# A change to a kernel

A Trainium2 kernel in raw Bass. Each change is traced through the code before it is run; then its result is given, and at the end why.

## The inputs

From the reference program:

~~~python
D_MODEL = 1024
BATCH = 1
SEQ = 256
DEPTH = 2
HEAD_DIM = 64
ATTN_SCALE = HEAD_DIM ** -0.5
ROPE_THETA = 10000.0
Q_BLOCK = 128
NEG_INF = -1e30
NORM_EPS = 1e-6
A_HEADS = D_MODEL // (4 * HEAD_DIM)
A_KV_HEADS = max(1, A_HEADS // 2)
A_WINDOW = 128
B_HEADS = D_MODEL // (4 * HEAD_DIM)
B_KV_HEADS = 1
CMP_STRIDE = 16
CMP_LEN = 2 * CMP_STRIDE
CMP_HIDDEN = 4 * HEAD_DIM
SLC_LEN = 64
SLC_TOPK = 16
NSA_WINDOW = 512
SLC_FORCED_SCORE = 1e9
C_HEAD_DIM = 128
C_HEADS = D_MODEL // (2 * C_HEAD_DIM)
CONV_WIDTH = 4
GDN_CHUNK = 64
D_FF_RAW = -(-8 * D_MODEL // 3)
D_FF = -(-D_FF_RAW // 256) * 256
A_Q = A_HEADS * HEAD_DIM
A_KV = A_KV_HEADS * HEAD_DIM
B_Q = B_HEADS * HEAD_DIM
B_KV = B_KV_HEADS * HEAD_DIM
B_GATES = 3 * B_HEADS
C_QK = C_HEADS * C_HEAD_DIM
MIX_WIDTH = A_Q + B_Q + C_QK
IN_SPLITS = (A_Q, A_KV, A_KV, B_Q, B_KV, B_KV, B_KV, B_KV, B_KV, B_KV, B_GATES, 3 * C_QK, C_QK, C_HEADS, C_HEADS)
IN_WIDTH = sum(IN_SPLITS)
N_HEADS = 16
A_HEADS_2 = 8
def setup_inputs(seed=0):
    out = dict(first_inputs(seed))
    for name, value in second_inputs(seed + 1).items():
        if name != "x":
            out[name + "_2"] = value
    return out
def setup_inputs(seed=0):
    import zlib
    import numpy as np
    out = dict(_drawn_inputs(seed))
    spreads = {}
    factors = {'attn_sinks': 5.828,
     'cmp_pe_k': 8.0,
     'cmp_pe_v': 3.861,
     'idx_k_norm_2': 3.211,
     'ffn_norm_2': 2.752,
     'conv_b_2': 2.769,
     'final_norm_2': 2.835}
    for name, (base, spread) in spreads.items():
        noise = np.random.default_rng([zlib.crc32(name.encode()), seed]).standard_normal(out[name].shape)
        drawn = base * np.exp(spread * noise) if base else spread * noise
        out[name] = jnp.asarray(drawn.astype(out[name].dtype))
    for name, factor in factors.items():
        out[name] = (out[name] * factor).astype(out[name].dtype)
    return out
~~~

## The kernel

This version passes the check below. Parts that the changes do not touch are left out, as marked.

~~~python
import concourse.bass as bass
from concourse import mybir
from contextlib import ExitStack
F32 = mybir.dt.float32
F32R = mybir.dt.float32r
ALU = mybir.AluOpType
ACT = mybir.ActivationFunctionType
AX = mybir.AxisListType
P = 128
S = 256
QT = S // P
D = 1024
KT = D // P
# ... lines 14 to 18 left out
CH = 512
# ... lines 20 to 23 left out
ADA_FIRST = 2 * D // CH
# ... lines 25 to 32 left out
NCH = QT * GH
NORM_AHEAD = 3
DEPTH = 3
LEVELS = 7
# ... lines 37 to 47 left out
CN = dict(ones=(0, 128), final1=(128, 8), final2=(136, 8), knorm=(144, 1), eps=(145, 1), cos=(146, 256), sin=(402, 256),
          ident=(658, 128), rot=(786, 128), halves=(914, 128), upper=(1042, 128), strict=(1170, 128), levels=(1298, 896),
# ... lines 50 to 54 left out
        self.eng, self.sem, self.n = eng, sem, 0
# ... lines 56 to 63 left out
def hybrid_then_mixture(nc, xT, c, vec1, vec2, consts, dist, table, ada, w_mix, w_tok, w_cmp, w_out, w_gu, w_dn,
# ... lines 65 to 86 left out
                ada_chunks(1)
        count["tile"] = ph["t0"] + len(ph["tile_event"])
        ph["u1"] = len(halves)
    def ada_chunks(n):
        for _ in range(n):
            if late_ada(len(ada_at)):
                ada_at.extend([None] * (2 + ADA_FIRST))
            ada_at.append(count["chunk"])
            chunk_end.append(("sums", len(ada_at)))
            count["chunk"] += 1
# ... lines 97 to 103 stand in the diff
        phase(f"in{l}", ["columns"] * 5 + ["tokens"], ada_after=IN_ADA)
        phase(f"tok{l}", ["rows"], KT * TOKW // 2)
        phase(f"cmp{l}", ["compress"] * 2)
        ada_chunks(4)
        phase(f"out{l}", OUT)
        phase(f"gu{l}", UP)
        phase(f"dn{l}", DOWN, FT * P // 2)
    phase("even", ["columns", "columns", "tokens"] * 2 + ["columns"] * 2)
    phase("tail", ["tail"], KT * TAILW // 2)
    phase("o0", OUT)
# ... lines 114 to 127 left out
    with ctx:
        def sb(name, shape):
            return ctx.enter_context(nc.sbuf_tensor(name, shape, F32))
        def sem(name):
            return ctx.enter_context(nc.semaphore(name))
# ... lines 133 to 146 left out
        mod = sb("mod", [P, L1, 48])
        gain = sb("gain", [P, L1, 2, KT])
# ... lines 149 to 200 left out
        MT = view(21056, NCH, P)
        QKT = view(1024, NCH, P)
        MbT = view(13312, 2, NCH, P)
# ... lines 204 to 237 left out
        def const(name):
            at, n = CN[name]
            return cn[:, at:at + n]
        ident = const("ident")
        upper = const("upper")
        def over(ap, n):
            return ap.rearrange("p (a m) -> p a m", a=1).to_broadcast([ap.shape[0], n, ap.shape[1]])
# ... lines 245 to 286 left out
        probs_ready = sem("probs_ready")
        trans_ready = sem("trans_ready")
        pt_ready = sem("pt_ready")
        pv_done = sem("pv_done")
        o_evac = sem("o_evac")
        gt_ready = sem("gt_ready")
        gt_copied = sem("gt_copied")
        g_arg = sem("g_arg")
        g_fun = sem("g_fun")
        g_ready = sem("g_ready")
# ... lines 297 to 303 stand in the diff
        dx_ready = sem("dx_ready")
        x_upd = sem("x_upd")
        u_ready = sem("u_ready")
        u_copied = sem("u_copied")
        state_ready = sem("state_ready")
        state_copied = sem("state_copied")
        ws_ready = sem("ws_ready")
        vnew_ready = sem("vnew_ready")
        o_ready = sem("o_ready")
        z_scaled = sem("z_scaled")
# ... lines 314 to 341 left out
        def hybrid_units(l):
            us = []
            for qt in range(QT):
                qs, w = slice(qt * P, qt * P + P), P * (qt + 1)
                rows = [(0, LO), (1, LO), (0, HI), (1, HI)]
                us.append(dict(
                    q=[rot[r, t, qs] for t, r in rows], k=[rot[r, 2, 0:w] for _, r in rows], w=w,
                    bias=over(const("causal0") if qt == 0 else const("band1"), NG), sink=vec(l, "sink"),
# ... lines 350 to 353 left out
            for qt in range(QT):
                qs, w = slice(qt * P, qt * P + P), P * (qt + 1)
                causal = over(const("causal0") if qt == 0 else const("causal1"), NG)
                cm = const("cmp_mask")[:, qt * N_CMP:(qt + 1) * N_CMP]
                cval = const("cmp_valid")[:, qt * N_CMP:(qt + 1) * N_CMP]
                gates = [small[:, 16 * qt + NG * b:16 * qt + NG * b + NG] for b in range(3)]
                us.append(dict(
                    q=[raw[r, 3 + t, qs] for t, r in heads], k=[kcT[r, :] for _, r in heads], w=N_CMP,
                    bias=over(cm, NG), valid=over(cval, NG), sink=None, gate=gates[0],
# ... lines 363 to 374 left out
        def biased_units(q0, k0, v0, groups, bset, g0, sel):
            us = []
            for g in range(groups):
                for qt in range(QT):
# ... lines 379 to 381 left out
                    us.append(dict(
# ... lines 383 to 385 left out
                        sel=over(selm[:, qt, 0:w], NG) if sel else None,
# ... lines 387 to 403 left out
        def _(sp):
# ... lines 405 to 424 left out
                else:
                    done = min(SLOTS, chunks)
                for j in range(done, chunks):
                    load(n0 + j, src[j], size)
            full = KT * CH
            def load_ada(m):
                load(ada_at[m], ada[m], full)
            for l in range(L1):
                if l == 0:
# ... lines 434 to 443 stand in the diff
                    load(at, w_mix[l][j], full)
                    if l == j == 0:
                        for dst, src in ((cn[:, CN_FIRST:CNW], consts[:, CN_FIRST:CNW]),
                                         (v1[:, :, V1_FIRST:V1W], vec1[:, :, V1_FIRST:V1W])):
                            sp.dma_start(dst, src).then_inc(consts_in, 16)
                    if j in IN_ADA:
                        load_ada(m + IN_ADA.index(j))
                load(phases[f"tok{l}"]["n0"], w_tok[l], KT * TOKW)
                load_phase(f"cmp{l}", w_cmp[l], 0, full)
                for j in range(2, 6):
                    load_ada(m + j)
# ... lines 455 to 484 left out
        def _(pe):
# ... lines 486 to 530 left out
            def columns_chunk(name, nn, j, src, first=None, after=None):
                for part in range(2):
                    u = phases[name]["u0"] + 2 * nn + part
# ... lines 534 to 545 left out
            def tokens_chunk(name, nn, j):
                for part in range(2):
                    u = phases[name]["u0"] + 2 * nn + part
# ... lines 549 to 557 left out
            def norm_sums(n):
                for k in range(KT):
                    if k % 2 == 0:
                        pe.wait_ge(sq_ready, 4 * n + k // 2 + 1)
                    last = nc.tensor.matmul(bank[:, 7, 0:S], const("ones"), h[:, k, :],
                                            start=(k == 0), stop=(k == KT - 1))
                last.then_inc(ssq_ready, 1)
            def modulations(m0, m1):
                for m in range(m0, m1):
                    pe.wait_ge(acc_ready, m + 1)
                    for t in range(4):
                        at = MOD_COL + 4 * m + t
                        sums_m = acc[:, m % 2, :] if ada_at[m] is not None else late_sums
                        last = nc.tensor.matmul(bank[:, 7, at:at + 1], sums_m[:, t * P:t * P + P],
                                                const("ones")[:, 0:1], start=True, stop=True)
                    last.then_inc(mod_ready, 1)
            def attention(name, m_next=None):
# ... lines 575 to 606 left out
                for u in range(u0, u1):
                    if m_next and u == u0 + 2:
                        modulations(m_next, m_next + 1)
# ... lines 610 to 632 left out
            def delta_net(l, m_next):
# ... lines 634 to 649 left out
                for lv in range(LEVELS):
                    if lv == 3:
                        modulations(m_next, m_next + 1)
                    pe.wait_ge(mb_ready, l * LEVELS + lv + 1)
                    for half in range(2):
                        if lv:
                            pe.wait_ge(x_upd, l * 2 * LEVELS + 2 * (lv - 1) + half + 1)
                        for i in range(4):
                            ch = 4 * half + i
                            last = nc.tensor.matmul(bank[:, half, i * P:i * P + P], MbT[:, lv % 2, ch, :],
                                                    X[:, ch, :] if lv else ident, start=True, stop=True)
                        last.then_inc(t1_ready, 1)
                    for half in range(2 if lv else 0):
                        pe.wait_ge(t1_copied, l * 2 * (LEVELS - 1) + 2 * (lv - 1) + half + 1)
                        for i in range(4):
                            ch = 4 * half + i
                            if lv < LEVELS - 1:
# ... lines 667 to 671 left out
                pe.wait_ge(x_upd, (l + 1) * 2 * LEVELS)
# ... lines 673 to 696 left out
                modulations(m_next + 1, m_next + 2)
# ... lines 698 to 700 left out
            def projection(name, done):
                pe.wait_ge(mix_ready, done)
                for nn in range(2):
                    columns_chunk(name, nn, 4 * nn, (hi_T, mix_lo))
            def up(name, first, m_next=None):
# ... lines 706 to 723 left out
                for j in range(SLOTS * turns, 11):
                    if m_next:
                        modulations(m_next + j - SLOTS * turns, m_next + j - SLOTS * turns + 1)
                    one(j, u0 + 2 * j + 1, t0 + 4 * j - 3)
            def down(name, done):
                ph = phases[name]
                for j in range(KT):
                    if name == "dn0" and j in NEXT_ADA:
# ... lines 732 to 734 left out
                        modulations(m, m + 1)
# ... lines 736 to 754 left out
            modulations(0, ADA_FIRST)
            n = 0
            for l in range(L1):
# ... lines 758 to 761 left out
                ph = phases[f"in{l}"]
                m = ADA_L * l + ADA_FIRST
                def rotate(j):
                    if 8 <= j < 14:
                        t = j - 8
                        pe.wait_ge(gemm_freed, ph["t0"] + t + 1)
                        if t >= 2:
                            pe.wait_ge(rope_done, 7 * l + t - 1)
                        nc.tensor.matmul(bank[:, 4 + t % 2, 0:S], const("rot"), raw[:, t, :], start=True, stop=True)\
                            .then_inc(rot_ready, 1)
# ... lines 772 to 781 stand in the diff
                for part in range(2):
                    u = phases[f"tok{l}"]["u0"] + part
                    half_in(u)
                    for qt in range(QT):
                        last = token_tile(bank[:, (22 + qt) % 4, 0:TOKW], split_half(u, TOKW), 0, TOKW, (hi_T, h_lo), qt,
# ... lines 787 to 792 stand in the diff
                for kv in range(2):
                    nn = phases[f"cmp{l}"]["n0"] + kv
                    chunk_in(nn)
                    w = ring[:, nn % SLOTS, :].rearrange("p (k n) -> p k n", k=CMP_PAIRS)
                    for ht in range(2):
                        at = (2 * kv + ht) * 16
                        for k in range(CMP_PAIRS):
                            last = nc.tensor.matmul(bank[:, 7, at:at + N_CMP], w[:, k, ht * P:ht * P + P],
                                                    xpe[:, kv, k, :], start=(k == 0), stop=(k == CMP_PAIRS - 1))
                    last.then_inc(gemm_ready, 1)
# ... lines 803 to 814 left out
                modulations(m + 2, m + 3)
# ... lines 816 to 827 left out
            for l, name in enumerate(("even", "odd")):
                norm_sums(n)
                j = 0
                for nn, kind in enumerate(phases[name]["kinds"]):
                    if kind == "tokens":
                        tokens_chunk(name, nn, j)
                        j += 2
                    else:
                        columns_chunk(name, nn, j, (hi_T, h_lo), norm_end[n] - KT)
                        j += 4
                if l == 0:
# ... lines 839 to 851 left out
                    nc.tensor.matmul(bank[:, 7, 0:S], const("halves"), tmp[:, 0, :], start=True, stop=True)\
# ... lines 853 to 877 left out
        def _(act):
            ch = Chain(act, act_chain)
            def norm_squares(n):
# ... lines 881 to 885 left out
                        for u in ahead if j < 3 else ahead[:-1]:
                            high(u)
                        act.wait_ge(gemm_freed, ph["t0"] + 2 * j + 2)
                    elif n:
                        act.wait_ge(x_ready, 2 * j + 2)
                    nc.scalar.activation(h[:, 2 * j:2 * j + 2, :], x[:, 2 * j:2 * j + 2, :], ACT.Square)\
                        .then_inc(sq_ready, 1)
                act.wait_ge(ssq_ready, n + 1)
                nc.scalar.activation(std[:, :], bank[:, 7, 0:S], ACT.Sqrt, bias=const("eps"), scale=1.0 / D)\
# ... lines 895 to 904 stand in the diff
                    else:
                        ins = nc.scalar.activation(hi_T[:, k, :], h[:, k, :], ACT.Identity, bias=shift[:, k:k + 1])
                    ins.then_inc(h_hi_ready, 1)
            def high(u, turn=None, late_now=False):
                if u >= len(halves) or (u in late and not late_now):
                    return
                n, part, size, _ = halves[u]
                slot, arrived = n % SLOTS, 16 * (n // SLOTS + 1)
                if part == 0:
# ... lines 914 to 965 left out
            def decays(l):
                act.wait_ge(g_arg, 4 * l + 3)
                nc.scalar.activation(small[:, 128:144], small[:, 128:144], ACT.Sqrt, bias=const("eps")).then_inc(g_fun, 1)
                act.wait_ge(g_arg, 4 * l + 4)
                nc.scalar.activation(Dm, Dm, ACT.Exp)
                nc.scalar.activation(small[:, 112:112 + NCH], small[:, 104:104 + NCH], ACT.Exp)
                nc.scalar.activation(small[:, 120:120 + NCH], small[:, 120:120 + NCH], ACT.Exp).then_inc(g_fun, 1)
            def delta_net(l):
                act.wait_ge(o_evac, evacs_before(stages[f"hybrid{l}"][1]))
                nc.scalar.activation(hi_T[:, 0:4, :], mix[:, 0:4, :], ACT.Copy).then_inc(mix_hi_ready, 1)
                for cc in range(2):
                    group(l, 6 + cc, kbqT[:, GH * cc:GH * cc + GH, 0, :])
                for cc in range(2):
                    group(l, 8 + cc, knT[:, GH * cc:GH * cc + GH, :])
# ... lines 980 to 986 stand in the diff
                        act.wait_ge(t1_ready, l * 2 * LEVELS + 2 * lv + half + 1)
                        nc.scalar.activation(T1[:, 4 * half:4 * half + 4, :],
                                             bank[:, half, :].rearrange("p (a n) -> p a n", a=4), ACT.Copy)\
                            .then_inc(t1_copied, 1)
                late_high(l, 2, AHEAD)
                act.wait_ge(u_ready, l + 1)
                for half in range(2):
                    nc.scalar.activation(U[:, 4 * half:4 * half + 4, :],
                                         bank[:, half, :].rearrange("p (a n) -> p a n", a=4), ACT.Copy)
# ... lines 996 to 999 left out
                for cc in range(2):
# ... lines 1001 to 1007 left out
                    nc.scalar.activation(small[:, at], small[:, 144 + GH * cc:148 + GH * cc], ACT.Sqrt,
                                         bias=const("eps"), scale=1.0 / GD).then_inc(o_std, 1)
# ... lines 1010 to 1024 left out
            for a in range(2):
                nc.scalar.activation(tab_rows[:, a, :], bank[0:16, a, 0:BIAS_W], ACT.Copy).then_inc(tab_copied, 1)
            act.wait_ge(tab_copied, 2)
            act.dma_start(bias_dram.rearrange("a h d -> h a d"), tab_rows[:, :, :]).then_inc(tab_out, 16)
            act.wait_ge(first_in, 16 * 3)
            norm_squares(0)
            n = 0
            for l in range(L1):
                if l:
                    norm_squares(n)
# ... lines 1035 to 1044 stand in the diff
                    for j in (2 * i, 2 * i + 1):
                        take(name, j, raw[:, j, :] if j < 8 else conv_in[:, j - 8, 3:3 + S], bank[:, j % 4, 0:S])
                    high(u0 + i + AHEAD)
                    if l == 0 and i == 7:
                        act.wait_ge(consts_in, 16 * 2)
                    if i in (7, 9):
                        conv_silu(l, (i - 7) // 2)
                high(u0 + 10 + AHEAD)
                for qt in range(QT):
                    take(name, 20 + qt, z[:, qt, :], bank[:, qt, :], ACT.Silu)
# ... lines 1055 to 1058 left out
                for qt in range(QT):
                    nc.scalar.activation(small[:, 16 * qt:16 * qt + 12], tokp[:, qt, GATES:GATES + 12], ACT.Exp, scale=-1.0)
                    last = nc.scalar.activation(small[:, 16 * qt + 12:16 * qt + 16], tokp[:, qt, B_COL:B_COL + 4],
                                                ACT.Exp, scale=-1.0)
# ... lines 1063 to 1075 left out
                norm_high(n + 1, mod[:, l, 24:32])
# ... lines 1077 to 1097 left out
            for l, name in enumerate(("even", "odd")):
                norm_squares(n)
                norm_high(n)
# ... lines 1101 to 1103 left out
                for nn, kind in enumerate(phases[name]["kinds"]):
                    if kind == "tokens":
                        half = 0 if nn in (2, 4) else 1
                        high(u0 + 2 * nn + AHEAD)
# ... lines 1108 to 1110 left out
                        high(u0 + 2 * nn + 1 + AHEAD)
                    else:
                        for part in range(2):
# ... lines 1114 to 1117 left out
                            high(u0 + 2 * nn + part + AHEAD)
                if l == 0:
# ... lines 1120 to 1127 left out
                    nc.scalar.activation(std[:, :], bank[:, 7, 0:S], ACT.Sqrt, bias=const("eps"), scale=1.0 / HD)\
                        .then_inc(ki_std, 1)
                    for i in range(QT * 4):
# ... lines 1131 to 1134 left out
                        nc.scalar.activation(
                            rel[:, i % 2, :, 0:w],
                            bank[:, 2 * (i % 2):2 * (i % 2) + 2, :].rearrange("p b (s n) -> p (b s) n", s=2)[:, :, 0:w],
                            ACT.Relu, scale=HD ** -0.5).then_inc(ix_relu, 1)
# ... lines 1139 to 1144 left out
                norm_high(n + 1)
# ... lines 1146 to 1148 left out
                def value_chunk(j, turn=None):
# ... lines 1150 to 1155 left out
                    for b in range(2):
                        act.wait_ge(gemm_ready, step + ph["e0"] + 4 * j + 2 * b + 2)
                        act.wait_ge(act_ready, products)
                        for half in range(2):
                            at = 4 * j + 2 * b + half if turn is None else turn * (4 * SLOTS) + 4 * j + 2 * b + half
                            at = slice(at, at + 1) if turn is None else bass.ds(at, 1)
                            last = nc.scalar.activation(cv[:, b, half, :], bank[:, 2 * b + half, 0:S], ACT.Identity,
                                                        bias=cb[:, at], scale=cw[:, 2, at])
# ... lines 1164 to 1177 left out
        def _(dve):
            V = nc.vector
            ch = Chain(dve, dve_chain)
            def rms(n):
                dve.wait_ge(std_ready, n + 1)
                ch(V.reciprocal(rstd[:, :], std[:, :]))
            def normalise_tile(k, scale, out, sig):
                V.scalar_tensor_tensor(out=out[:, k, :], in0=x[:, k, :], scalar=scale[:, k:k + 1], in1=rstd[:, :],
                                       op0=ALU.mult, op1=ALU.mult).then_inc(sig, 1)
            def normalise_into(n, scale, out, sig):
# ... lines 1188 to 1200 stand in the diff
                        ins = V.tensor_tensor(h_lo[:, k, :], h[:, k, :], hi_T[:, k, :].bitcast(F32), ALU.subtract)
                    else:
                        ins = V.scalar_tensor_tensor(out=h_lo[:, k, :], in0=h[:, k, :], scalar=shift[:, k:k + 1],
                                                     in1=hi_T[:, k, :].bitcast(F32), op0=ALU.add, op1=ALU.subtract)
                    ins.then_inc(h_ready, 1)
                    if k + NORM_AHEAD < KT:
                        normalise_tile(k + NORM_AHEAD, scale, h, hn_ready)
                if norm_input[n]:
                    low(phases[norm_input[n]]["u1"] - 1 + AHEAD)
            def low(u, turn=None):
                if u >= len(halves) or u in late:
                    return
                n, part, size, _ = halves[u]
                at = slice(part * size, (part + 1) * size)
                dve.wait_ge(w_hi_ready, u + 1 if turn is None else turn * (2 * SLOTS) + u + 1)
                V.tensor_tensor(w_lo[:, n % SLOTS, at], ring[:, n % SLOTS, at], w_hi[:, u % AHEAD, 0:size].bitcast(F32),
                                ALU.subtract).then_inc(w_lo_ready, 1)
# ... lines 1218 to 1226 left out
            def attention(name, steps=()):
                u0, u1 = stages[name]
                def logits(u):
# ... lines 1230 to 1235 left out
                    ch(V.scalar_tensor_tensor(out=out, in0=s_ps, scalar=SCALE, in1=U["bias"], op0=ALU.mult, op1=ALU.add))
# ... lines 1237 to 1239 left out
                    if U["sink"] is not None:
                        ch(red)
                        ch(V.scalar_tensor_tensor(out=negm[:, b, :], in0=U["sink"], scalar=-1.0, in1=negm[:, b, :],
                                                  op0=ALU.mult, op1=ALU.min))
                        red = V.tensor_tensor(esink[:, b, :], U["sink"], negm[:, b, :], ALU.add)
                    red.then_inc(logits_done, 1)
                def recip(u):
# ... lines 1247 to 1251 left out
                    if U["gate"] is not None:
                        ch(r)
                        r = V.tensor_tensor(rec[:, b, :], rec[:, b, :], U["gate"], ALU.mult)
# ... lines 1255 to 1281 left out
            def softplus(l):
                ch(V.tensor_tensor(ga3, tokp[:, :, A_COL:A_COL + 4], over(vec(l, "dt"), QT), ALU.add))
                ch(V.tensor_scalar(relu, ga, 0.0, None, ALU.max))
                ch(V.scalar_tensor_tensor(out=small[:, 80:88], in0=ga, scalar=-1.0, in1=ga, op0=ALU.mult, op1=ALU.min))
# ... lines 1286 to 1292 left out
                ch(V.scalar_tensor_tensor(out=g.rearrange("p (c h) -> p c h", c=QT),
                                          in0=relu.rearrange("p (c h) -> p c h", c=QT), scalar=-1.0, in1=over(ea, QT),
                                          op0=ALU.mult, op1=ALU.mult))
                V.tensor_copy(gB, along(g, P)).then_inc(g_ready, 1)
                dve.wait_ge(gt_copied, 13 * l + 4)
                for qk in range(2):
                    ch(V.tensor_tensor(sq_tok, tok[:, qk], tok[:, qk], ALU.mult))
# ... lines 1300 to 1316 left out
            def operands(l):
                def step0():
                    dve.wait_ge(g_fun, 4 * l + 3)
                    ch(V.reciprocal(rqk, rqk))
                    ch(V.tensor_scalar(rqk[:, 0:NCH], rqk[:, 0:NCH], GD ** -0.5, None, ALU.mult))
                    dve.wait_ge(gt_copied, 13 * l + 6)
                    ch(V.tensor_tensor(qn, tok[:, 0], along(rqk[:, 0:NCH], GD), ALU.mult))
                def step1():
                    ch(V.tensor_tensor(kn, tok[:, 1], along(rqk[:, NCH:2 * NCH], GD), ALU.mult))
                def step2():
                    ch(V.tensor_tensor(vb, tok[:, 2], along(beta, GD), ALU.mult))
                def step3():
                    ch(V.tensor_tensor(kb, kn, along(beta, GD), ALU.mult))
                def step4():
                    dve.wait_ge(g_fun, 4 * l + 4)
                    ch(V.tensor_tensor(Dm, Dm, over(upper, NCH), ALU.mult))
                def step5():
                    ch(V.tensor_tensor(kbg, kb[:, GH:NCH], along(eg[:, GH:NCH], GD), ALU.mult))
                    ch(V.tensor_tensor(kd, kn[:, 0:GH], along(ekd[:, 0:GH], GD), ALU.mult))
                def step6():
                    V.tensor_tensor(qd, qn[:, GH:NCH], along(eg[:, GH:NCH], GD), ALU.mult).then_inc(scaled, 1)
                    dve.wait_ge(scaled, l + 1)
                return [step0, step1, step2, step3, step4, step5, step6]
            def delta_net(l, m_next):
                mix_low(3 * l + 1, slice(0, 4), slice(0, S))
                weigh(m_next)
                for b in range(4):
                    dve.wait_ge(kq_ready, 4 * l + b + 1)
                    ps = bank[:, KQ_BANKS[b], :].rearrange("p (i a n) -> p i a n", i=2, a=2)
# ... lines 1346 to 1352 stand in the diff
                        if lv == 0:
                            dve.wait_ge(mb_ready, l * LEVELS + 1)
                            dve.wait_ge(t1_ready, l * 2 * LEVELS + half + 1)
                            ps = bank[:, half, :].rearrange("p (a n) -> p a n", a=4)
                            V.tensor_tensor(X[:, hs], over(ident, 4), ps, ALU.subtract)
                            V.tensor_tensor(XT[:, hs], over(ident, 4), MbT[:, 0, hs], ALU.subtract).then_inc(x_upd, 1)
                        else:
                            dve.wait_ge(dx_ready, l * 2 * (LEVELS - 1) + 2 * (lv - 1) + half + 1)
                            if lv < LEVELS - 1:
                                ps = bank[:, 2 + half, :].rearrange("p (a n) -> p a n", a=4)
# ... lines 1363 to 1365 left out
                weigh(m_next + 1)
# ... lines 1367 to 1371 left out
                for cc in range(2):
# ... lines 1373 to 1375 left out
                    for i in range(GH):
                        last = V.scalar_tensor_tensor(
                            out=o_n[:, GH * cc + i, :], in0=bank[:, 4 + 2 * cc, i * P:i * P + P],
                            scalar=small[:, 152 + GH * cc + i:153 + GH * cc + i],
                            in1=z[:, cc, i * GD:i * GD + GD], op0=ALU.mult, op1=ALU.mult)
# ... lines 1381 to 1386 left out
            def residual(name, gate):
                ph = phases[name]
                each = 2 if ph["kinds"][0] == "down" else 1
                for k in range(KT):
                    if name == "dn0" and k in NEXT_ADA[:-1]:
                        weigh(ADA_L + 1 + NEXT_ADA.index(k))
                    if name == "dn0" and k == KT - 1:
                        dve.wait_ge(mod_ready, ADA_L + ADA_FIRST)
                        modulation(1, 0, ADA_FIRST)
# ... lines 1396 to 1401 left out
                    else:
                        ins = V.scalar_tensor_tensor(out=x[:, k, :], in0=ps, scalar=gate[:, k:k + 1], in1=x[:, k, :],
                                                     op0=ALU.mult, op1=ALU.add)
                    ins.then_inc(gemm_freed, 1)
                    used = range(ph["u0"] + 2 * k, ph["u0"] + 2 * k + 2) if each == 2 else [ph["u0"] + k // 2] * (k % 2)
                    for u in used:
                        if u < ph["u1"] - 1:
                            low(u + AHEAD)
            def weigh(m):
                at = ada_at[m]
                if at is None:
                    dve.wait_ge(late_in, 16 * (ada_alone.index(m) + 1))
                    dve.wait_ge(mod_ready, m)
                    w, out = ada_late, late_sums
                else:
                    dve.wait_ge(slot_in[at % SLOTS], 16 * (at // SLOTS + 1))
                    if m >= 2:
                        dve.wait_ge(mod_ready, m - 1)
                    w, out = ring[:, at % SLOTS, :].rearrange("p (k n) -> p k n", k=KT), acc[:, m % 2, :]
                ch(V.tensor_scalar(out, w[:, 0, :], c_silu[:, 0:1], None, ALU.mult))
                for k in range(1, KT):
                    ins = V.scalar_tensor_tensor(out=out, in0=w[:, k, :], scalar=c_silu[:, k:k + 1], in1=out,
                                                 op0=ALU.mult, op1=ALU.add)
                    if k < KT - 1:
                        ch(ins)
                ins.then_inc(acc_ready, 1)
            def highest(qt):
                w = P * (qt + 1)
                mask = const("causal0") if qt == 0 else const("causal1")
# ... lines 1431 to 1434 left out
                ch(V.tensor_scalar(selm[:, qt, 0:w], work[:, 0, 0:w], -2e38, NEG, ALU.is_gt, ALU.mult))
            def modulation(l, m0, m1, read=None):
                at = MOD_COL + 4 * ADA_L * l
                ins = V.tensor_tensor(mod[:, l, 4 * m0:4 * m1], bank[:, 7, at + 4 * m0:at + 4 * m1],
# ... lines 1439 to 1444 left out
            def norm_gain(l, part):
                return V.scalar_tensor_tensor(out=gain[:, l, part, :], in0=mod[:, l, 24 * part + 8:24 * part + 16],
                                              scalar=1.0, in1=vec(l, ("norm_mix", "norm_ffn")[part]),
                                              op0=ALU.add, op1=ALU.mult)
            V.memset(conv_in[:, :, 0:3], 0.0).then_inc(act_ready, 1)
            dve.wait_ge(act_ready, 1)
            dve.wait_ge(c_ready, 1)
            for m in range(ADA_FIRST):
                if m == 2:
                    rms(0)
                weigh(m)
            n = 0
            for l in range(L1):
                if l:
# ... lines 1459 to 1478 stand in the diff
                    ch(V.tensor_tensor(tmp[:, 1, :], bank[:, 4 + t % 2, 0:S], const("sin"), ALU.mult))
                    V.tensor_tensor(rot[:, t, :], tmp[:, 0, :], tmp[:, 1, :], ALU.add).then_inc(rope_done, 1)
# ... lines 1481 to 1486 stand in the diff
                        base = raw[rows, 6 + kv, :].rearrange("p (n q a) -> p a q n", q=8, a=2)[:, two]
                        for hf in range(2):
                            last = V.tensor_tensor(
                                xpe[rows, kv, 8 * hf:8 * hf + 8, :], base[:, :, hf:hf + N_CMP],
                                along(vec(l, pe_name)[rows, 8 * hf:8 * hf + 8], N_CMP), ALU.add)
                    last.then_inc(xpe_ready, 1)
                cw = vec(l, "conv").rearrange("p (j t) -> p j t", j=4)
                for part in range(3):
                    dve.wait_ge(gemm_freed, t0 + 8 + 4 * part + 4)
                    for tap in range(4):
                        if tap:
                            ch.wait()
                        for t in range(4 * part, 4 * part + 4):
                            src, wt = conv_in[:, t, tap:tap + S], cw[:, tap, t:t + 1]
                            if tap == 0:
                                ins = V.tensor_scalar(conv[:, t, :], src, wt, None, ALU.mult)
                            else:
                                ins = V.scalar_tensor_tensor(out=conv[:, t, :], in0=src, scalar=wt, in1=conv[:, t, :],
                                                             op0=ALU.mult, op1=ALU.add)
# ... lines 1506 to 1513 left out
                weigh(m + 2)
                decays(l)
                weigh(m + 3)
# ... lines 1517 to 1519 left out
                modulation(l, ADA_FIRST, ADA_L - 2)
                ch(norm_gain(l, 1))
                dve.wait_ge(w_lo_ready, phases[f"out{l}"]["u0"] + AHEAD)
                residual(f"out{l}", mod[:, l, 16:24])
                normalise(n + 1, gain[:, l, 1, :], mod[:, l, 24:32])
                ph = phases[f"gu{l}"]
                def gate_chunk(j, turn=None):
                    step = 0 if turn is None else turn * (4 * SLOTS)
                    tiles = 0 if turn is None else turn * (2 * SLOTS)
                    for b in range(2):
# ... lines 1530 to 1533 left out
                        V.tensor_tensor(act_T[:, at, :], sg[:, b, :].rearrange("p (a n) -> p a n", a=1),
                                        bank[:, 2 * b + 1, 0:S].rearrange("p (a n) -> p a n", a=1), ALU.mult)\
                            .then_inc(gemm_freed, 2)
                        low(ph["u0"] + 2 * j + b + AHEAD, turn)
# ... lines 1538 to 1540 left out
                weigh(m + 6)
# ... lines 1542 to 1544 left out
                for j in range(SLOTS * turns, 11):
                    if j == SLOTS * turns:
                        weigh(m + 7)
# ... lines 1548 to 1550 left out
                if l == 0:
                    weigh(ADA_L)
                residual(f"dn{l}", mod[:, l, 40:48])
                n += 2
            dve.wait_ge(vec2_in, 16)
            normalise_into(n, const("final1"), x, x_ready)
            low(phases["dn1"]["u1"] - 1 + AHEAD)
            n += 1
            for l, name in enumerate(("even", "odd")):
                normalise(n, vec_b(l, "norm_attn"))
                for u in range(phases[name]["u0"], phases["tail" if l == 0 else name]["u1"]):
                    low(u + AHEAD)
                if l == 0:
                    dve.wait_ge(ki_std, 1)
                    ch(V.reciprocal(rstd[:, :], std[:, :]))
                    V.scalar_tensor_tensor(out=qk2[:, 24, :], in0=qk2[:, 24, :], scalar=const("knorm"), in1=rstd[:, :],
                                           op0=ALU.mult, op1=ALU.mult).then_inc(ki_ready, 1)
                    ch(V.tensor_scalar(wi, wi, 16 ** -0.5, None, ALU.mult))
                    for i in range(QT * 4):
                        qt, g, w = i // 4, i % 4, P * (i // 4 + 1)
                        dve.wait_ge(ix_relu, i + 1)
                        for s in range(NG):
                            col = wi[:, qt, NG * g + s:NG * g + s + 1]
                            src = rel[:, i % 2, s, 0:w]
                            if g == 0 and s == 0:
                                ins = V.tensor_scalar(score[:, qt, 0:w], src, col, None, ALU.mult)
                            else:
                                ins = V.scalar_tensor_tensor(out=score[:, qt, 0:w], in0=src, scalar=col,
                                                             in1=score[:, qt, 0:w], op0=ALU.mult, op1=ALU.add)
# ... lines 1580 to 1589 left out
                normalise(n + 1, vec_b(l, "norm_ffn"))
                ph = phases[f"up{l}"]
                cw = vec_b(l, "conv_w").rearrange("p (j t) -> p j t", j=3)
                def value_chunk(j, turn=None):
                    step = 0 if turn is None else turn * (4 * SLOTS)
                    tiles = 0 if turn is None else turn * (2 * SLOTS)
                    for b in range(2):
                        dve.wait_ge(cv_ready, tiles + FT * l + 2 * j + b + 1)
                        for tap in (1, 0):
                            shift = 2 - tap
                            for half in range(2):
# ... lines 1601 to 1604 left out
                                V.scalar_tensor_tensor(out=cv[:, b, half, shift:S], in0=bank[:, 2 * b + half, 0:S - shift],
                                                       scalar=cw[:, tap, at], in1=cv[:, b, half, shift:S],
                                                       op0=ALU.mult, op1=ALU.add)\
                                    .then_inc(tap_done if tap else gemm_freed, 1)
                        low(ph["u0"] + 2 * j + b + AHEAD, turn)
                    for b in range(2):
# ... lines 1611 to 1614 left out
                        V.tensor_tensor(act_T[:, at, :], sg[:, b, :].rearrange("p (a n) -> p a n", a=1),
                                        cv[:, b, 0, :].rearrange("p (a n) -> p a n", a=1), ALU.mult).then_inc(act_ready, 1)
# ... lines 1617 to 1625 left out
            normalise_into(n, const("final2"), h, h_ready)
        @block.gpsimd
        def _(pool):
            ch = Chain(pool, pool_chain)
            G = nc.gpsimd
            def attention(name):
                u0, u1 = stages[name]
                for u in range(u0, u1):
# ... lines 1634 to 1636 left out
                    ins = G.tensor_tensor(out, out, along(rec[:, b, :], w), ALU.mult)
                    if U.get("valid") is not None:
                        ch(ins)
                        ins = G.tensor_tensor(out, out, U["valid"], ALU.mult)
                    ins.then_inc(probs_ready, 1)
            def low(u):
                n, part, size, _ = halves[u]
                at = slice(part * size, (part + 1) * size)
                pool.wait_ge(w_hi_ready, u + 1)
                G.tensor_tensor(w_lo[:, n % SLOTS, at], ring[:, n % SLOTS, at], w_hi[:, u % AHEAD, 0:size].bitcast(F32),
                                ALU.subtract).then_inc(w_lo_ready, 1)
            for l in range(L1):
                u0, u1 = phases[f"in{l}"]["u0"] + (AHEAD if l else 1), phases[f"tok{l}"]["u1"]
                pool.wait_ge(w_lo_ready, u0)
                for u in range(u0, u1):
                    low(u)
                attention(f"hybrid{l}")
                if l == 0:
                    pool.wait_ge(consts_in, 16 * 2)
# ... lines 1656 to 1663 stand in the diff
                    G.tensor_tensor(MbT[:, lv % 2], MT, over(lm, NCH), ALU.mult).then_inc(mb_ready, 1)
                for u in range(phases[f"out{l}"]["u0"], phases[f"out{l}"]["u0"] + AHEAD):
                    low(u)
                pool.wait_ge(mix_ready, 3 * (l + 1))
                for m in ada_alone[(2 + ADA_FIRST) * l:(2 + ADA_FIRST) * (l + 1)]:
                    if m > ada_alone[(2 + ADA_FIRST) * l]:
                        pool.wait_ge(acc_ready, m)
                    pool.dma_start(ada_late, ada[m].rearrange("p (k n) -> p k n", k=KT)).then_inc(late_in, 16)
            for name in ("even", "odd"):
                attention(name)
def shape_constants():
# ... lines 1675 to 1687 left out
    parts["strict"] = i < j
    parts["levels"] = np.concatenate([(i // (2 * b) == j // (2 * b)) & (i // b % 2 == 0) & (j // b % 2 == 1)
                                      for b in (1 << n for n in range(LEVELS))], axis=1)
# ... lines 1691 to 1785 left out
~~~

## The check

Each version is built for the chip and then run in the instruction-level simulator with its race detector on. The run must end, and the outputs must be finite and agree with the reference within bounds. A version can fail by a data race, a semaphore race, a deadlock, NaN or inf, wrong values, a read of memory that it has not written, or a refusal by the build. The simulator fills memory that was never written with NaN and refuses most reads of bytes that still belong to an earlier tile.

## Change 1, to the kernel above

~~~diff
--- before.py
+++ after.py
@@ -97,7 +97,7 @@
     def late_ada(m):
         return ADA_L - 2 <= m < ADA_L + ADA_FIRST or m >= ADA - 2
     NEXT_ADA = (1, 3, 5, 7)
-    IN_ADA = (1, 3)
+    IN_ADA = (2, 4)
     UP, DOWN, OUT = ["columns"] * 11, ["down"] * 8, ["columns"] * 2
     ada_chunks(ADA_FIRST)
     for l in range(L1):
@@ -297,7 +297,6 @@
         gc_ready = sem("gc_ready")
         scaled = sem("scaled")
         kq_ready = sem("kq_ready")
-        mt_ready = sem("mt_ready")
         mb_ready = sem("mb_ready")
         t1_ready = sem("t1_ready")
         t1_copied = sem("t1_copied")
@@ -434,10 +433,11 @@
                     for dst, src in ((dist_sb[:, :, :], dist), (table_sb[:, :], table)):
                         sp.dma_start(dst, src).then_inc(tables_in, 16)
                     load_ada(0)
+                    load_ada(1)
                     for dst, src in ((x[:, :, :], xT), (cn[:, 0:CN_FIRST], consts[:, 0:CN_FIRST]),
                                      (v1[:, :, 0:V1_FIRST], vec1[:, :, 0:V1_FIRST])):
                         sp.dma_start(dst, src).then_inc(first_in, 16)
-                    for m in range(1, ADA_FIRST):
+                    for m in range(2, ADA_FIRST):
                         load_ada(m)
                 m = ADA_L * l + ADA_FIRST
                 for j, at in enumerate(phases[f"in{l}"]["at"]):
@@ -772,10 +772,8 @@
                 for nn in range(5):
                     if l == 0 and nn == 2:
                         pe.wait_ge(consts_in, 16 * 2)
-                    if nn == 4:
-                        modulations(m, m + 1)
                     columns_chunk(f"in{l}", nn, 4 * nn, (hi_T, h_lo), norm_end[n] - KT, rotate)
-                modulations(m + 1, m + 2)
+                modulations(m, m + 1)
                 tokens_chunk(f"in{l}", 5, 20)
                 for qt in range(QT):
                     tile_free(f"tok{l}", qt)
@@ -787,6 +785,7 @@
                                           KT // 2 * part, KT // 2)
                         if part == 1 or qt == QT - 1:
                             last.then_inc(gemm_ready, 1)
+                modulations(m + 1, m + 2)
                 pe.wait_ge(gemm_freed, phases[f"out{l}"]["t0"])
                 token_major(l, 0, 4)
                 pe.wait_ge(xpe_ready, 2 * (l + 1))
@@ -895,10 +894,8 @@
                     .then_inc(std_ready, 1)
                 if ph:
                     high(ahead[-1])
-            def norm_high(n, shift=None, between=None):
+            def norm_high(n, shift=None):
                 for k in range(KT):
-                    if between and k == NORM_AHEAD:
-                        between()
                     act.wait_ge(hn_ready, KT * split_norms.index(n) + k + 1)
                     if shift is None:
                         ins = nc.scalar.activation(hi_T[:, k, :], h[:, k, :], ACT.Copy)
@@ -980,7 +977,7 @@
                 for cc in range(2):
                     group(l, 10 + cc, kbqT[:, GH * cc:GH * cc + GH, 1, :])
                 group(l, 12, qdT)
-                act.wait_ge(mt_ready, l + 1)
+                act.wait_ge(mb_ready, l * LEVELS + 1)
                 late_high(l, 0, 2)
                 for lv in range(1, LEVELS):
                     for half in range(2):
@@ -1035,10 +1032,10 @@
                 if l == 0:
                     act.wait_ge(tab_out, 16)
                 u0, name = phases[f"in{l}"]["u0"], f"in{l}"
-                def first_high():
+                if l == 0:
                     high(0)
                     high(1)
-                norm_high(n, mod[:, l, 0:8], first_high if l == 0 else None)
+                norm_high(n, mod[:, l, 0:8])
                 if l == 0:
                     high(2)
                 for i in range(10):
@@ -1188,13 +1185,11 @@
                 rms(n)
                 for k in range(KT):
                     normalise_tile(k, scale, out, sig)
-            def normalise(n, scale, shift=None, between=None):
+            def normalise(n, scale, shift=None):
                 if n:
                     rms(n)
                 for k in range(NORM_AHEAD):
                     normalise_tile(k, scale, h, hn_ready)
-                if between:
-                    between()
                 for k in range(KT):
                     dve.wait_ge(h_hi_ready, KT * split_norms.index(n) + k + 1)
                     if shift is None:
@@ -1346,7 +1341,9 @@
                     ch.mark(V.tensor_tensor(MT[:, 2 * b:2 * b + 2], ps[:, :, 0, :], Dm[:, 2 * b:2 * b + 2], ALU.mult))
                     ch.mark(V.tensor_tensor(QKT[:, 2 * b:2 * b + 2], ps[:, :, 1, :], Dm[:, 2 * b:2 * b + 2], ALU.mult))
                 ch.wait()
-                V.tensor_tensor(MT, MT, over(const("strict"), NCH), ALU.mult).then_inc(mt_ready, 1)
+                if l:
+                    dve.wait_ge(mb_ready, l * LEVELS)
+                V.tensor_tensor(MbT[:, 0], MT, over(const("levels")[:, 0:P], NCH), ALU.mult).then_inc(mb_ready, 1)
                 for lv in range(LEVELS):
                     for half in range(2):
                         hs = slice(4 * half, 4 * half + 4)
@@ -1459,20 +1456,20 @@
                     ch(V.memset(conv_in[:, :, 0:3], 0.0))
                 if l == 0:
                     dve.wait_ge(first_in, 16 * 3)
+                    low(0)
                     dve.wait_ge(mod_ready, ADA_FIRST)
                     modulation(0, 0, ADA_FIRST)
                     norm_gain(0, 0).then_inc(mod_read, 1)
                     dve.wait_ge(mod_read, 1)
-                normalise(n, gain[:, l, 0, :], mod[:, l, 0:8], (lambda: low(0)) if l == 0 else None)
+                normalise(n, gain[:, l, 0, :], mod[:, l, 0:8])
                 m = ADA_L * l + ADA_FIRST
                 u0 = phases[f"in{l}"]["u0"]
                 if l == 0:
                     dve.wait_ge(consts_in, 16 * 2)
-                weigh(m)
                 t0 = phases[f"in{l}"]["t0"]
                 for t in range(6):
                     if t == 2:
-                        weigh(m + 1)
+                        weigh(m)
                     dve.wait_ge(gemm_freed, t0 + t + 1)
                     dve.wait_ge(rot_ready, 6 * l + t + 1)
                     ch.mark(V.tensor_tensor(tmp[:, 0, :], raw[:, t, :], const("cos"), ALU.mult))
@@ -1481,6 +1478,7 @@
                     dve.wait_ge(rope_done, 7 * l + t + 1)
                 V.tensor_copy(rot[LO, 6, :], rot[HI, 5, :])
                 V.tensor_copy(rot[HI, 6, :], rot[LO, 5, :]).then_inc(rope_done, 1)
+                weigh(m + 1)
                 dve.wait_ge(gemm_freed, t0 + 8)
                 for kv, pe_name in enumerate(("pe_k", "pe_v")):
                     for two, rows in enumerate((LO, HI)):
@@ -1656,8 +1654,8 @@
                 pool.wait_ge(gemm_freed, phases[f"in{l}"]["t0"] + 22)
                 z4 = z.rearrange("p c (h n) -> p (c h) n", h=GH)
                 G.tensor_tensor(z4, z4, over(vec(l, "gnorm"), NCH), ALU.mult).then_inc(z_scaled, 1)
-                pool.wait_ge(mt_ready, l + 1)
-                for lv in range(LEVELS):
+                pool.wait_ge(mb_ready, l * LEVELS + 1)
+                for lv in range(1, LEVELS):
                     if lv >= 2:
                         pool.wait_ge(x_upd, l * 2 * LEVELS + 2 * (lv - 1))
                     lm = const("levels")[:, lv * P:lv * P + P]
~~~

### Trace

1. Hunks in order:
 - `IN_ADA` (1, 3) → (2, 4): positions of two adaLN chunks in the weight ring.
 - Semaphore `mt_ready` removed.
 - SP: `load_ada(1)` moves ahead of the x, cn and v1 loads; the loop then starts at 2.
 - PE: `modulations(m, m + 1)` moves behind chunk 4, `modulations(m + 1, m + 2)` behind the tok matmuls (bank 7, `acc_ready`, `mod_ready`).
 - ACT: `norm_high` loses `between`; `high(0)` and `high(1)` run before it; `delta_net` waits on `mb_ready`.
 - DVE: `normalise` loses `between`; `low(0)` runs before the `mod_ready` wait; level 0 of `MbT` is written by DVE in place of the strict mask; `weigh(m)` goes to t == 2, `weigh(m + 1)` behind the rope loop.
 - Pool: waits `mb_ready`, loop starts at level 1.

2. Ring size. SLOTS stands in an omitted line. In `up`, `for j in range(SLOTS * turns, 11)` runs `modulations(m_next + j - SLOTS * turns, ...)`, and DVE supplies exactly `weigh(m + 6)` and `weigh(m + 7)`. Two trips fit SLOTS = 3, turns = 3. AHEAD = 3 fits `high(0..2)` followed by `high(u0 + i + AHEAD)`. `ADA_FIRST` = 2*1024/512 = 4.

3. Chunk order, l = 0: ada0..3 = 0..3, c0 = 4, c1 = 5, c2 = 6, ada4 = 7, c3 = 8, c4 = 9, ada5 = 10, c5 = 11, tok = 12, cmp = 13, 14. SP issues `load(at, ...)` and then `if j in IN_ADA: load_ada(m + IN_ADA.index(j))`, the same order, provided that `phase` (body omitted) places its ada chunk after index j; it receives the same tuple. SP and numbering share the one constant.

4. Can the ring deadlock now that `weigh(4)` is later? Chunk n waits for the end of chunk n - 3.
 - ada4 (7) waits c0's end, c3 (8) waits c1, c4 (9) waits c2. None needs `weigh(4)`.
 - ada5 (10) waits ada4's sums. `weigh(4)` runs at t == 2, after ropes 0 and 1. Those need `rot_ready` 1 and 2, issued after tiles 8 and 9 in c2. PE's rotate t = 2 waits `rope_done` 1 and t = 3 waits `rope_done` 2, both met before the weigh. Rotate t = 4 in c3 waits `rope_done` 3, behind the weigh, which needs only chunk 7.
 - c5 (11) waits c3's end; tok (12) waits c4's; cmp0 (13) waits `acc_ready` 6 from `weigh(5)`, which follows rope 5 and needs chunk 10.
 - ACT `high(u0 + 10)` at i = 7 needs c5, hence `weigh(4)`, which needs only earlier tiles. `high(u0 + 12)` at i = 9 needs tok, hence c4's end, and both takes of i = 9 are c4's last.
 No cycle.

5. The acc buffers. `weigh(4)` waits `mod_ready` 3, met by `modulations(0, 4)`. `weigh(5)` waits `mod_ready` 4, also met. `weigh(6)` waits `mod_ready` 5, which is `modulations(4)` behind c4; PE reaches it because `acc_ready` 5 comes at t == 2. `modulations(5)` behind tok waits `acc_ready` 6, raised before the conv work. DVE's next wait, `gemm_freed` t0 + 8, depends on earlier PE work. For l = 1, m is ADA_L + 4 and the same differences hold; its predecessors' modulations are required by `modulation(1, 0, ADA_FIRST)` before layer 1.

6. Bank 7. `modulations` uses start and stop per column and sits between finished groups, so it splits no accumulation. Readers at that time: the Sqrt of `bank[:, 7, 0:S]` finished before h existed, and `modulation(0, 0, ADA_FIRST)` precedes `normalise`. The tok matmuls write banks (22 + qt) % 4 = 2, 3 and cmp comes later on the same engine. The Trainium skill says that matmuls complete in program order, and its collision rule concerns two engines on one bank and quadrant, or two matmuls from different row tiles of one tiling mode; no second engine is found here, and the matmuls into bank 7 all contract over 128 partitions, so they share one row tile.

7. Startup. ada1 goes to slot 1, still free at n < SLOTS. ada3 (chunk 3) waits for `weigh(0)`, c0 for `weigh(1)`; both weighs precede `rms(0)`. `high(0)` and `high(1)` are the two halves of c0, so c1 is not needed. ACT reaches them after `norm_squares(0)` and `tab_out`, none of which needs `low(0)`.
 Does `low(0)` before `mod_ready` close a cycle? It waits `w_hi_ready` 1 only; `weigh(3)` has already been issued, so PE's modulations advance independently. Removing `between` leaves three tiles ahead through `hn_ready`, and ACT answers each with `h_hi_ready`.
 Pool starts at `w_lo_ready` 1, raised by `low(0)`, so the u order is kept. The layouts of `w_hi` and `w_lo` are omitted; `tab_out` is still waited for before `high(0)`, so the table rows have left by then.

8. The mask. `strict` is i < j. A level with block b keeps i // b even, j // b odd, in the same 2b block: that forces i < j. Each level is a subset of strict, so MT unmasked times levels equals the old product. The printed readers of MT are only the level products. Closed by the definition of `parts["levels"]`.

9. New DVE write. `ch.mark` twice per b, then `ch.wait()`, so MT has landed before it is read; the Trainium skill warns that DVE program order alone does not make such a read safe, and the wait supplies it. The operands are SBUF, `levels` [128, 128] broadcast over NCH = 8, the shape Pool used. `levels` lies beyond 1298 and `consts_in` 32 was waited for by DVE in l = 0.
 DVE later reads `MbT[:, 0, hs]` behind `dve.wait_ge(mb_ready, l * LEVELS + 1)`; PE waits on the same value.

10. `mb_ready` has two incrementing engines. l = 0: DVE raises it to 1; Pool waits ≥ 1, then raises 2..7. l = 1: DVE waits ≥ 7, raises 8; Pool waits ≥ 8, raises 9..14. Each value has one possible source, every hand-over is ordered by a wait. ACT's `mb_ready` ≥ 7l + 1 is met by DVE's raise alone.

11. Overwrites. Pool level 1 writes half 1 of `MbT`; in l = 1 its earlier reader, level 5 of layer 0, ended before the x_upd chain DVE followed. Level 2 writes half 0 after `x_upd` ≥ 14l + 2, i.e. after T1 and XT of level 0. DVE's write of half 0 in l = 1 follows level 6 of layer 0 through `dx_ready`. MT's rewrite in l = 1 precedes the `mb_ready` wait, but Pool's last MT read fed PE's level 6, whose `dx_ready` DVE consumed. Pool's z multiply no longer precedes the write of `MbT`; z has to stay live until `o_n` reads it, so sharing would break the old code also. Other views over 13312..15360 are omitted; the old write was gated by the same kq products plus Pool's attention, whose results DVE has consumed.

12. Weighing: no fault found. The riskiest new access is DVE's write of `MbT[:, 0]` with a shared `mb_ready`, closed by `dve.wait_ge(mb_ready, l * LEVELS)` and Pool's `mb_ready` ≥ 7l + 1. The remaining risk lies in omitted views and `phase`. The forecast is a pass.

Verdict before the run: it passes the check (chance of passing: 87 in 100).

### Result

The version passed the check.

## Why change 1 passed

A near version deadlocked:

~~~text
DeadlockException: Deadlock detected!
simulate(): machine quiescent with 56 timeline(s) still parked — deadlock:
  core 0 I-10336: parked on SemWait { wait: SyncWait { sync_type: semaphore, id: 108, ant_name: Some("gemm_ready"), wait_mode: sem_ge_imm, wait_value: Some(14), wait_reg: None }, receive_overhead_ns: 8 }
  core 0 I-12630: parked on SemWait { wait: SyncWait { sync_type: semaphore, id: 106, ant_name: Some("slot_in1"), wait_mode: sem_ge_imm, wait_value: Some(64), wait_reg: None }, receive_overhead_ns: 11 }
[cut]
~~~

From that version to this one (the hunks that bear on the fault; 6 others are left out):

~~~diff
--- before.py
+++ after.py
@@ -98,5 +98,5 @@
         return ADA_L - 2 <= m < ADA_L + ADA_FIRST or m >= ADA - 2
     NEXT_ADA = (1, 3, 5, 7)
-    IN_ADA = (3, 4)
+    IN_ADA = (2, 4)
     UP, DOWN, OUT = ["columns"] * 11, ["down"] * 8, ["columns"] * 2
     ada_chunks(ADA_FIRST)
@@ -1467,9 +1467,8 @@
                 if l == 0:
                     dve.wait_ge(consts_in, 16 * 2)
-                weigh(m)
                 t0 = phases[f"in{l}"]["t0"]
                 for t in range(6):
                     if t == 2:
-                        weigh(m + 1)
+                        weigh(m)
                     dve.wait_ge(gemm_freed, t0 + t + 1)
                     dve.wait_ge(rot_ready, 6 * l + t + 1)
@@ -1480,4 +1479,5 @@
                 V.tensor_copy(rot[LO, 6, :], rot[HI, 5, :])
                 V.tensor_copy(rot[HI, 6, :], rot[LO, 5, :]).then_inc(rope_done, 1)
+                weigh(m + 1)
                 dve.wait_ge(gemm_freed, t0 + 8)
                 for kv, pe_name in enumerate(("pe_k", "pe_v")):
~~~

The order holds most narrowly in the weight ring of layer 0. A DVE `weigh` inside the rope loop blocks every later rope, and PE's rotations wait for those ropes: `pe.wait_ge(rope_done, 7 * l + t - 1)`.

With `IN_ADA = (2, 4)` the chunks are c2 = 6, ada4 = 7, c3 = 8, c4 = 9, ada5 = 10, for three slots. `weigh(m)` at `t == 2` needs chunk 7, whose slot c0 left. `weigh(m + 1)`, now behind all ropes, needs chunk 10, whose slot ada4 left. Neither waits for a rope still to come.

In the near version, `IN_ADA = (3, 4)` made c3 = 7 and ada4 = 8, with ada5 still 10. Its `weigh(m + 1)` at `t == 2` waited for chunk 10: slot 10 % 3 = 1, value 16 * (10 // 3 + 1) = 64, the message's `slot_in1` wait. That slot needed c3's end, while c3's rotation t = 4 waited for `rope_done` 3, behind this weigh. The wait for `gemm_ready` 14 is likely ACT's at tile 13.

The earlier passing kernel kept `weigh(m + 1)` at `t == 2` safely: with `(1, 3)`, ada5 was chunk 9, in the slot of ada4, weighed before the ropes. The rule comes from the code.

On a chip. No chip run of this version is shown, and a pass in the simulator leaves that open.

The trace in hindsight. Step 4 decided it: it followed each chunk to the one three earlier and set the weighs against `rope_done`. Step 2 inferred SLOTS = 3 and AHEAD = 3 from printed loops. The message's 64 on `slot_in1` agrees with three slots; AHEAD is only consistent. Step 3 rested on the omitted body of `phase`, and step 11 on omitted views. The pass shows no fault there in the simulated run, without displaying those lines. The startup change is not among the differences shown from the near version, and six hunks are left out, so of what is shown only the pass bears on step 7. Either the new `IN_ADA` or the later weighs alone appears enough to break the cycle (not run).

To carry over. When a chunk moves in a shared ring or its consumer moves on its engine, follow the slot to the chunk that must leave it, and check that this chunk's end does not wait for work queued behind the consumer.
